# A change to a kernel

A Trainium2 kernel in raw Bass. Each change is traced through the code before it is run; then its result is given, and at the end why.

## The inputs

From the reference program:

~~~python
D_MODEL = 1024
BATCH = 1
SEQ = 256
DEPTH = 1
PLE_DIM = 256
GMLP_WIDTH = 1024
GMLP_GROUPS = 8
GMLP_CHUNK = 128
MOBA_HEADS = 8
MOBA_HEAD_DIM = 128
MOBA_WIDTH = MOBA_HEADS * MOBA_HEAD_DIM
MOBA_BLOCK = 256
MOBA_TOPK = 3
MOBA_QCHUNK = 32
REL_BUCKETS = 32
REL_MAX_DISTANCE = 1024
PEER_HEADS = 8
PEER_N_KEYS = 128
PEER_N_EXPERTS = PEER_N_KEYS * PEER_N_KEYS
PEER_TOPK = 16
PEER_KEY_DIM = 256
PEER_KEY_HALF = PEER_KEY_DIM // 2
PEER_TOK_CHUNK = 128
IN_WIDTHS = (GMLP_WIDTH, GMLP_WIDTH, MOBA_WIDTH, MOBA_WIDTH, MOBA_WIDTH, D_MODEL, D_MODEL)
IN_TOTAL = sum(IN_WIDTHS)
LN_EPS = 1e-5
NEG_INF = -1e30
_first_inputs = first_inputs
_narrow_inputs = first_inputs
DEPTH_2 = 2
N_MIXERS = 3
HEAD_DIM = 64
N_HEADS = D_MODEL // HEAD_DIM
D_FF = 4 * D_MODEL
ROPE_THETA = 10000.0
NORM_EPS = 1e-6
NEG_INF_2 = -1e30
NSA_KV_GROUPS = 4
NSA_CMP_LEN = 32
NSA_CMP_STRIDE = 16
NSA_CMP_HIDDEN = 4 * HEAD_DIM
NSA_SEL_LEN = 64
NSA_TOP_N = 16
NSA_WINDOW = 512
NSA_SEL_QBLOCK = 32
def setup_inputs(seed=0):
    out = dict(first_inputs(seed))
    for name, value in second_inputs(seed + 1).items():
        if name != "x":
            out[name + "_2"] = value
    for name, value in third_inputs(seed + 2).items():
        if name != "x":
            out[name + "_3"] = value
    return out
def setup_inputs(seed=0):
    import zlib
    import numpy as np
    out = dict(_drawn_inputs(seed))
    spreads = {}
    factors = {'norm_g_2': 8.0,
     'nsa_cmp_pos_2': 6.475,
     'fox_b_f_2': 3.433,
     'c_3': 3.462,
     'ada_w_3': 3.309,
     'ada_b_3': 8.0,
     'norm1_w_3': 8.0,
     'norm2_w_3': 8.0,
     'final_norm_w_3': 7.536,
     'm_w_in_3': 7.485,
     'm_i_bias_3': 24.396,
     'm_f_bias_3': 8.0,
     'm_conv_w_3': 8.0,
     'm_conv_b_3': 64.0,
     'm_norm_w_3': 8.0,
     'm_w_out_3': 7.55,
     'h_w_in_3': 6.355,
     'h_norm_w_3': 64.0,
     'h_w_out_3': 6.298,
     'ffn_w_gate_3': 6.019,
     'ffn_w_up_3': 5.619,
     'ffn_w_down_3': 5.657,
     'moe_router_3': 8.0,
     'moe_w_gate_3': 8.0,
     'moe_w_up_3': 7.524,
     'moe_w_down_3': 7.494}
    for name, (base, spread) in spreads.items():
        noise = np.random.default_rng([zlib.crc32(name.encode()), seed]).standard_normal(out[name].shape)
        drawn = base * np.exp(spread * noise) if base else spread * noise
        out[name] = jnp.asarray(drawn.astype(out[name].dtype))
    for name, factor in factors.items():
        out[name] = (out[name] * factor).astype(out[name].dtype)
    return out
~~~

## The kernel

This version passes the check below. Parts that the changes do not touch are left out, as marked.

~~~python
import math
from contextlib import ExitStack, contextmanager
import concourse.bass as bass
import numpy as np
from concourse import mybir
F32 = mybir.dt.float32
F32R = mybir.dt.float32r
BF16 = mybir.dt.bfloat16
U32 = mybir.dt.uint32
ALU = mybir.AluOpType
ACT = mybir.ActivationFunctionType
AX = mybir.AxisListType
P = 128
TOKENS = 256
TT = TOKENS // P
D = 1024
DK = D // P
CHUNK = 4096
RING = 4
WIDE = 512
NEG = -1e30
ALPHA = 2.0 ** 0.25
LN_EPS = 1e-5
RMS_EPS = 1e-6
# ... lines 25 to 31 left out
SLOTS = EXPERTS + EXTRA
# ... lines 33 to 144 left out
    bias = np.concatenate([toeplitz[:, :P, :P], toeplitz[:, P:, :]], 2).transpose(1, 0, 2).reshape(P, -1)
# ... lines 146 to 191 left out
    def __init__(self, eng, sem):
        self.eng, self.sem, self.n = eng, sem, 0
# ... lines 194 to 242 left out
    def wait(self, eng, c, turn=None):
# ... lines 244 to 250 left out
class Parts:
    SLOTS = 4
    def __init__(self, stream, kinds, hi, lo, high_ready, split, block_used):
        self.stream, self.hi, self.lo = stream, hi, lo
        self.high_ready, self.split, self.block_used = high_ready, split, block_used
        self.blocks = [(stream.taken + n, kind, q) for n, kind in enumerate(kinds) if kind != "." for q in range(4)]
        self.n_high = self.n_low = self.n_used = 0
# ... lines 258 to 283 left out
        c, _, q = self.blocks[b]
# ... lines 285 to 298 left out
def build(nc, d, widths, offsets):
    ctx = ExitStack()
    with ctx:
# ... lines 302 to 305 left out
        def sbuf(name, shape, dt=F32, mem=ctx):
            return mem.enter_context(buffer(name, shape, dt))
# ... lines 308 to 319 left out
        hT = sbuf("hT", [P, DK, TOKENS])
        n_cols = max(o + n for o, n in offsets["cols"].values())
        cols = sbuf("cols", [P, n_cols])
        ident = sbuf("ident", [P, P])
# ... lines 324 to 330 stand in the diff
        loaded = [ctx.enter_context(nc.semaphore(f"chunk_loaded_{i}")) for i in range(RING)]
        quarter_loaded = [ctx.enter_context(nc.semaphore(f"quarter_loaded_{i}")) for i in range(3)]
        used = ctx.enter_context(nc.semaphore("chunk_used"))
        row_used = ctx.enter_context(nc.semaphore("row_used"))
# ... lines 335 to 338 left out
        def col(name, n=0, rows=P):
            o = offsets["cols"][name][0] + n
            return cols[0:rows, o:o + 1]
# ... lines 342 to 345 left out
        def product_t(pe, rhs, blocks, at, ready, freed, banks=4):
# ... lines 347 to 360 left out
        def product_n(pe, lhsT, at, ready, freed, tiles=TT, k_tiles=DK):
# ... lines 362 to 375 left out
        PARTS = ("high_ready", "split", "block_used")
# ... lines 377 to 386 left out
        def parts_t(pe, weights, x_parts, at, ready, freed, x_ready=None):
# ... lines 388 to 404 left out
        def parts_n(pe, weights, x_parts, at, ready, freed, x_ready=None):
# ... lines 406 to 424 left out
        def bank_n(at, n=WIDE):
            return ps[:, 4 + 2 * (at % 2):6 + 2 * (at % 2), 0:n]
        ALL_T = [(n * P, P) for n in range(4)]
        def keep_warm(pe, n, bank):
            columns = ones[:].bitcast(BF16)
            for _ in range(n):
                pe.matmul(ps[:, bank, :], columns[:, 0:P], columns, start=True, stop=True, skip_group_check=True)
        def transposes(pe, src, ready, freed, blocks=DK, banks=4, first=0):
            for b in range(blocks):
# ... lines 434 to 437 left out
                last.then_inc(ready, 1)
        stats = sbuf("stats", [P, TT, 2, 6])
# ... lines 440 to 450 stand in the diff
        def halves(ap):
            return ap.rearrange("p (c n) -> p c n", c=2)
# ... lines 453 to 485 stand in the diff
# ... lines 486 to 497 left out
            dve.wait_ge(rstd_ready, 1)
            for t in range(TT):
                last = dve.scalar_tensor_tensor(out[:, t, :], y[:, t, :], rstd[:, t:t + 1], b, ALU.mult, ALU.add)
# ... lines 501 to 536 stand in the diff
                    else:
                        dve.wait_ge(self.act_hi, b // 2 + 1)
                        dve.tensor_tensor(self.parts[1][:, b, :], hT[:, b, :], self.parts[0][:, b, :],
                                          ALU.subtract).then_inc(self.ready, 1)
        with signals("x_loaded", "pool_step") as (x_loaded, pool_step), nc.Block() as block:
# ... lines 542 to 549 left out
            def _(pool):
# ... lines 551 to 556 stand in the diff
                pool.affine_select(out=ident[:], in_=ident[:], compare_op=ALU.not_equal, fill=1.0, base=0,
# ... lines 558 to 567 left out
        def mixers(mem):
# ... lines 569 to 581 left out
                def _(sp):
                    sp.dma_start(buf[:], d["mix"]).then_inc(params_loaded, 16)
                    stream.feed(sp, 10)
                    sp.dma_start(x[:], d["x"]).then_inc(x_loaded, 16)
                    sp.wait_ge(x_loaded, 16)
# ... lines 587 to 643 left out
                def _(sp):
                    sp.dma_start(buf_rel[:], d["rel"]).then_inc(rel_loaded, 16)
                    sp.wait_ge(rel_loaded, 16)
# ... lines 647 to 666 left out
                def _(pool):
                    for g in range(8):
                        pool.wait_ge(mixed_read, g + 1)
                        pool.tensor_tensor(uT[:, g, :], uT[:, g, :], gate[:, g % 2, :], ALU.mult).then_inc(gated, 1)
# ... lines 671 to 689 left out
            with signals("g_ready", "g_read", "t_ready", "t_read", "summed", "part_hi", "part_ready", "u_ready", *PARTS,
# ... lines 691 to 696 left out
                def _(sp):
                    stream.feed(sp, 8)
# ... lines 699 to 744 left out
                def _(pool):
                    for b in range(DK):
                        pool.wait_ge(t_read, DK + b + 1)
# ... lines 748 to 756 stand in the diff
                block = own.enter_context(nc.Block())
                @block.sync
                def _(sp):
                    sp.dma_start(buf_ln[:], d["ln1"]).then_inc(params_loaded, 16)
                    stream.feed(sp, 2)
# ... lines 762 to 771 left out
                def _(dve):
                    step = Chain(dve, dve_step)
                    weights.low(dve, 8)
                    for at in range(2):
                        dve.wait_ge(n_ready, at + 1)
                        for t in range(TT):
# ... lines 778 to 780 left out
                            if at == 1:
                                step(last)
                                dve.tensor_scalar(less_mean[:, t:t + 1], row_sum[:, t, 0:1], row_sum[:, t, 1:2], -1.0 / D,
                                                  ALU.add, ALU.mult).then_inc(mean_ready, 1)
# ... lines 785 to 798 stand in the diff
                act.wait_ge(turned, b + 1)
                act.activation(out[:, b, :], ps[:, b % 4, 0:TOKENS], ACT.Copy).then_inc(turned_read, 1)
        class HeadsT:
            SIGNALS = ("o_high_ready", "o_ready")
            def __init__(self, parts):
                self.parts = parts
            def begin(self, sems, mem):
                self.high_ready, self.ready = sems
            def turn(self, pe):
                pe.wait_ge(self.ready, 4)
            def high(self, act):
                for b in range(4):
                    act.activation(self.parts[0][:, 2 * b:2 * b + 2, :], ps[:, 4 + b, :].rearrange("p (k n) -> p k n", k=2),
                                   ACT.Copy).then_inc(self.high_ready, 1)
            def low(self, dve):
                for b in range(4):
                    dve.wait_ge(self.high_ready, b + 1)
                    o = slice(2 * b, 2 * b + 2)
                    dve.tensor_tensor(self.parts[1][:, o, :], ps[:, 4 + b, :].rearrange("p (k n) -> p k n", k=2),
                                      self.parts[0][:, o, :], ALU.subtract).then_inc(self.ready, 2)
            def operands(self, dve, weights):
# ... lines 820 to 827 stand in the diff
                    scored, scores_read, biased, exped, probs_ready, probs_turned, turned_copied, weighted, dve_step), \
                    ExitStack() as mem:
# ... lines 830 to 899 left out
        def feed_forward(kind, tiles, act_func, x_parts, gates=1, starts=True, stops=True, scale_by=None, work=None,
# ... lines 901 to 912 left out
            with signals("up_ready", "acted", "scaled_ready", "full_ready", "high_ready", "hidden_ready", "down_done",
# ... lines 914 to 1022 left out
                def _(act):
# ... lines 1024 to 1044 left out
                            split_down(j + 1, i)
# ... lines 1046 to 1056 stand in the diff
                        dve.wait_ge(up_hi_ready, later(j + 1, i))
                        dve.tensor_tensor(up_lo[:, j % 2, :], raw(j)[:, 0:n_up], up_hi[:, j % 2, :], ALU.subtract).then_inc(up_split, 1)
# ... lines 1059 to 1116 left out
                        step(j)
# ... lines 1118 to 1127 stand in the diff
            x_parts = token_parts(mem)
# ... lines 1129 to 1161 left out
                    def _(sp):
                        sp.dma_start(buf[:], d["peer"]).then_inc(params_loaded, 16)
                        stream.feed(sp, 7)
# ... lines 1165 to 1233 left out
                    def _(act):
                        for n in range(TT * groups // 4):
                            act.wait_ge(scored, n + 1)
                            act.activation(score[:, n // 4, n % 4 * 4:n % 4 * 4 + 4, :],
                                           ps[:, n % 4, :].rearrange("p (b n) -> p b n", b=4), ACT.Copy).then_inc(score_read, 1)
                    @block.gpsimd
                    def _(pool):
                        pool.iota(key_no[:], pattern=[[1, KEYS]], base=0, channel_multiplier=0,
                                  allow_small_or_imprecise_dtypes=True)
# ... lines 1243 to 1258 left out
                    def _(sp):
                        stream.feed(sp, len(SEARCH_CHUNKS))
                    @block.gpsimd
                    def _(pool):
                        pool.memset(cond_at[:], 0.0).then_inc(zeroed, 1)
                        pool.memset(one_at[:, 0:BAND - 1], 0.0)
                        pool.memset(one_at[:, BAND - 1:BAND], 1.0)
                        pool.memset(one_at[:, BAND:], 0.0)
# ... lines 1267 to 1343 left out
            with ExitStack() as dense:
# ... lines 1345 to 1353 left out
# ... lines 1354 to 1361 stand in the diff
                def _(sp):
                    for g in range(ADA_ROWS // BIAS_ROWS):
                        sp.dma_start(mod[g * BAND + ADA_ROWS:(g + 1) * BAND, :],
                                     d["ada"][g * BIAS_ROWS:(g + 1) * BIAS_ROWS, :]).then_inc(bias_loaded, 16)
                    sp.wait_ge(bias_loaded, 16 * (ADA_ROWS // BIAS_ROWS))
                @block.tensor
                def _(pe):
                    keep_warm(pe, 40, 0)
                @block.vector
                def _(dve):
                    step = Chain(dve, dve_step)
                    for t in range(TT):
# ... lines 1374 to 1388 stand in the diff
# ... lines 1389 to 1414 left out
                def _(sp):
                    stream.feed(sp, len(SPREAD_CHUNKS))
# ... lines 1417 to 1507 left out
        def early_down(acted_of, gates, work):
            full = work[:, 1]
            first = stream.taken
            with signals("full_ready", "high_ready", "hidden_ready", "down_done", "down_hi_ready", "down_split") as (
# ... lines 1512 to 1518 left out
                def _(sp):
                    stream.feed(sp, EARLY // 4)
# ... lines 1521 to 1561 left out
                def _(pe):
# ... lines 1563 to 1585 left out
# ... lines 1586 to 1598 stand in the diff
                if beside is not None:
                    beside.begin(sems[len(PARTS):])
# ... lines 1601 to 1603 left out
                    def _(sp):
                        stream.feed(sp, 2)
# ... lines 1606 to 1620 left out
                def _(act):
# ... lines 1622 to 1644 stand in the diff
                        mixer.operands(dve, weights)
                        dve.wait_ge(n_ready, 1)
                        dve.tensor_tensor(weighed_y[:, :, 0:WIDE], bank_n(0), spread(g[:, 0:WIDE], 1, TT), ALU.mult).then_inc(y_weighed, 1)
# ... lines 1648 to 1673 stand in the diff
            x_parts = token_parts(mem)
            with ExitStack() as mix:
# ... lines 1676 to 1688 left out
                with signals("params_loaded", "t_ready", "t_read", "n_ready", "n_read", "pool_step", "rot_made", "rotated", "with_sin",
# ... lines 1690 to 1695 left out
                    norm = PreNorm(lambda b: col("norm_g", b), x_parts, sems[len(PARTS):], own)
                    block = own.enter_context(nc.Block())
                    @block.sync
                    def _(sp):
                        sp.dma_start(buf[:], d["nsa"]).then_inc(params_loaded, 16)
                        stream.feed(sp, 6)
                        sp.wait_ge(params_loaded, 16)
                    @block.tensor
                    def _(pe):
# ... lines 1705 to 1737 left out
# ... lines 1738 to 1745 stand in the diff
# ... lines 1746 to 1755 left out
                    def _(dve):
# ... lines 1757 to 1783 left out
# ... lines 1784 to 1790 stand in the diff
# ... lines 1791 to 1827 left out
                    def _(sp):
                        stream.feed(sp, 2)
# ... lines 1830 to 1968 left out
                attention(16, scores, logits, lambda i, g, s: v_tok[:, s, of(i)[2], 2 * of(i)[0] + g, :], out,
# ... lines 1970 to 1976 stand in the diff
            x_parts = token_parts(mem)
            with ExitStack() as mix:
# ... lines 1979 to 1986 left out
                with signals("params_loaded", "t_ready", "t_read", "n_ready", "n_read", "act_step", "dve_step", "summed",
# ... lines 1988 to 1991 left out
                    norm = PreNorm(lambda b: col("norm_g", 2 * DK + b), x_parts, sems[len(PARTS):], own, xhat=v)
# ... lines 1993 to 2002 left out
                    def _(pe):
# ... lines 2004 to 2025 left out
# ... lines 2026 to 2033 stand in the diff
                                act.activation(forget[:, 0], ps[0:HEADS_B, 0, 0:TOKENS], ACT.Identity,
                                               bias=col("b_f", rows=HEADS_B)).then_inc(t_read, 1)
# ... lines 2036 to 2052 left out
                    def _(dve):
# ... lines 2054 to 2073 left out
                        for n in range(2):
                            dve.wait_ge(n_ready, n + 1)
# ... lines 2076 to 2082 stand in the diff
                        pool.affine_select(out=pick[:], in_=pick[:], compare_op=ALU.not_equal, fill=-1.0, base=0,
# ... lines 2084 to 2100 left out
                          lambda i, a: i % 2 == 0)
# ... lines 2102 to 2113 stand in the diff
                    gated_y = mixer.squares
# ... lines 2115 to 2121 left out
                    def _(pe):
                        beside.select(pe)
                if mixer is not None:
                    @block.sync
                    def _(sp):
                        stream.feed(sp, 2)
# ... lines 2128 to 2135 left out
                def _(act):
                    if mixer is not None:
# ... lines 2138 to 2142 left out
                        for c in range(2):
# ... lines 2144 to 2155 stand in the diff
                        mixer.operands(dve, weights)
# ... lines 2157 to 2174 left out
                    def _(sp):
                        sp.dma_start(*ahead).then_inc(ahead_loaded, 16)
                        sp.wait_ge(ahead_loaded, 16)
        class GateRows:
            SIGNALS = ("repeated", "repeated_read")
            def __init__(self, layer, gates):
                self.rows = [layer * 12 + piece * 2 + half for piece in (2, 5) for half in range(2)]
                self.gates = [gate[:, half * WIDE:half * WIDE + WIDE] for gate in gates for half in range(2)]
# ... lines 2183 to 2196 left out
            def __init__(self, shifts, gates, gain):
                super().__init__(0, gates)
                self.shifts, self.gain = shifts, gain
# ... lines 2200 to 2226 left out
            def __init__(self, o, gate, first_w, parts):
                self.o, self.gate, self.first_w, self.parts = o, gate, first_w, parts
# ... lines 2229 to 2280 left out
        def mlstm(mem, x_parts, normalise):
# ... lines 2282 to 2290 left out
            with ExitStack() as conv, signals(
# ... lines 2292 to 2317 left out
                def _(sp):
                    stream.feed(sp, 7)
                @block.tensor
                def _(pe):
# ... lines 2322 to 2363 left out
                    for p in range(n_pairs):
# ... lines 2365 to 2369 left out
                        for h in (2 * p, 2 * p + 1):
                            pe.wait_ge(near_ready, h + 1)
                            pe.wait_ge(far_ready, h + 1)
                            for b in range(3):
                                last = pe.transpose(ps[:, 2 + h % 2, b * P:b * P + P], probs[h][:, b * P:b * P + P], ident[:])
                            last.then_inc(probs_turned, 1)
# ... lines 2376 to 2383 stand in the diff
                        if at in (4, 5):
                            act.activation(gate_t[:, at - 4], ps[lanes, at % 4, 0:TOKENS], ACT.Identity,
                                           bias=col("i_bias" if at == 4 else "f_bias", rows=HEADS_C)).then_inc(t_read, 1)
# ... lines 2387 to 2500 left out
                            dve.tensor_scalar(o, o, total[:, h, 0:1], None, ALU.mult).then_inc(near_ready, 1)
# ... lines 2502 to 2508 stand in the diff
            return HeadNorm(v, out_gate, 0, x_parts)
        def hgrn2(mem, normalise):
# ... lines 2511 to 2538 left out
            with own, signals("t_ready", "t_read", "n_ready", "n_read", "g_copied", "act_step", "dve_step", "diff_ready", "exped",
# ... lines 2540 to 2548 left out
                def _(sp):
                    stream.feed(sp, 8)
                @block.tensor
                def _(pe):
                    norm.turn(pe)
                    at = 0
                    for _ in range(4):
                        at = parts_t(pe, weights, x_parts, at, t_ready, t_read, norm.ready if at == 0 else None)
                    for n in range(4):
# ... lines 2558 to 2565 stand in the diff
# ... lines 2566 to 2588 left out
                def _(dve):
# ... lines 2590 to 2624 left out
# ... lines 2625 to 2631 stand in the diff
# ... lines 2632 to 2748 left out
        def mixture(normalise, scratch):
            with signals("logits_ready", "nat_ready", "nat_high", "nat_split", "shares_ready", "exped", "assigned_ready", "ranked",
# ... lines 2751 to 3068 left out
                def _(act):
# ... lines 3070 to 3116 left out
                    for g in range(tiles):
# ... lines 3118 to 3132 left out
                        if g + 1 < tiles:
# ... lines 3134 to 3139 stand in the diff
                    step = Chain(pool, pool_step)
                    pool.iota(number[:], pattern=[[1, EXPERTS]], base=0, channel_multiplier=0, allow_small_or_imprecise_dtypes=True)
                    pool.iota(position, pattern=[[1, P]], base=1, channel_multiplier=0, allow_small_or_imprecise_dtypes=True)
# ... lines 3143 to 3149 stand in the diff
                fox(own, buf_end)
# ... lines 3151 to 3172 left out
# ... lines 3173 to 3188 stand in the diff
                def _(sp):
                    for t in range(TT):
                        sp.wait_ge(normed, t + 1)
                        sp.dma_start(d["out"][:, t, :], x[:, t, :]).then_inc(stored, 16)
                    sp.wait_ge(stored, 16 * TT)
# ... lines 3194 to 3204 left out
    for section, parts in _param_layout(a).items():
# ... lines 3206 to 3224 left out
~~~

## The check

Each version is built for the chip and then run in the instruction-level simulator with its race detector on. The run must end, and the outputs must be finite and agree with the reference within bounds. A version can fail by a data race, a semaphore race, a deadlock, NaN or inf, wrong values, a read of memory that it has not written, or a refusal by the build. The simulator fills memory that was never written with NaN and refuses most reads of bytes that still belong to an earlier tile.

## Change 1, to the kernel above

~~~diff
--- before.py
+++ after.py
@@ -324,7 +324,8 @@
         ones = sbuf("ones", [P, TOKENS])
         mask = sbuf("mask", [P, TRI])
         eps_ln = sbuf("eps_ln", [P, 1])
-        minus_half = sbuf("minus_half", [P, 16])
+        eps_rms = sbuf("eps_rms", [P, 1])
+        minus_half = sbuf("minus_half", [P, TT])
         mod = sbuf("mod", [P, WIDE])
         band_row = sbuf("band_row", [P, BAND])
         ps = ctx.enter_context(nc.psum_tensor("ps", [P, 8, WIDE], F32))
@@ -440,11 +441,11 @@
         moments = sbuf("moments", [P, TT, 2])
         squares = sbuf("squares", [P, TT, 2])
         x_squares = sbuf("x_squares", [P, TT, 2])
-        x_square_parts = [1]
         row_sum = sbuf("row_sum", [P, TT, 2])
         less_mean = sbuf("less_mean", [P, TT])
         root_of_one = sbuf("root_of_one", [P, 1])
         spare = sbuf("spare", [P, TT])
+        x_root, y_root, first_half = moments[:, :, 0], moments[:, :, 1], spare
         rstd = sbuf("rstd", [P, TT])
         def y_banks(t):
             return ps[:, 4 + 2 * t:6 + 2 * t, :]
@@ -453,33 +454,33 @@
         def power(pool, var_ready, rstd_ready):
             pool.wait_ge(var_ready, 1)
             pool.tensor_tensor(rstd[:], spare[:], minus_half[:, 0:TT], ALU.pow).then_inc(rstd_ready, 1)
-        def token_powers(pool, var_ready, rstd_ready):
-            for t in range(TT):
-                pool.wait_ge(var_ready, t + 1)
-                pool.tensor_tensor(rstd[:, t:t + 1], spare[:, t:t + 1], minus_half[:, 0:1], ALU.pow).then_inc(rstd_ready, 1)
+        def warm_root(act):
+            act.activation(root_of_one[:], ones[:, 0:1], ACT.Sqrt)
+        def invert(dve, root, rooted, t, inverted):
+            dve.wait_ge(rooted, t + 1)
+            dve.reciprocal(rstd[:, t:t + 1], root[:, t:t + 1]).then_inc(inverted, 1)
+            dve.wait_ge(inverted, t + 1)
         def mean_square(act, out, of, to):
             return act.activation(out, of, ACT.Square, scale=D ** -0.5, accum_out=to)
-        def variance(dve, sums, t, parts):
-            if parts == 2:
-                return dve.tensor_scalar(spare[:, t:t + 1], sums[:, t, 0:1], sums[:, t, 1:2], RMS_EPS, ALU.add, ALU.add)
-            return dve.tensor_scalar(spare[:, t:t + 1], sums[:, t, 0:1], RMS_EPS, None, ALU.add)
-        def square_x(act, x_ready, junk, t):
+        def square_x(act, x_ready, junk, t, x_squared):
             act.wait_ge(x_ready, t + 1)
-            mean_square(act, junk[:, t, :], x[:, t, :], x_squares[:, t, 0:1])
-        def center(act, mean_ready, junk, squared):
+            mean_square(act, junk[:, t, :], x[:, t, :], x_squares[:, t, 0:1]).then_inc(x_squared, 1)
+            act.wait_ge(x_squared, t + 1)
+            act.activation(x_root[:, t:t + 1], x_squares[:, t, 0:1], ACT.Sqrt, bias=eps_rms[:])
+        def center(act, mean_ready, junk, squared, rooted):
             for t in range(TT):
                 act.wait_ge(mean_ready, t + 1)
                 act.activation(junk(t), halves(x[:, t, :]), ACT.Square, bias=less_mean[:, t:t + 1],
                                accum_out=squares[:, t, 0:1]).then_inc(squared, 1)
-        def norm_rows(dve, z, g, b, mean_ready, squared, var_ready, rstd_ready, weighed, normed):
+                act.wait_ge(squared, t + 1)
+                act.activation(y_root[:, t:t + 1], squares[:, t, 0:1], ACT.Sqrt, scale=1.0 / D, bias=eps_ln[:]).then_inc(rooted, 1)
+        def norm_rows(dve, z, g, b, mean_ready, rooted, inverted, weighed, normed):
             for t in range(TT):
                 dve.wait_ge(mean_ready, t + 1)
                 dve.scalar_tensor_tensor(z[:, t, :], x[:, t, :], less_mean[:, t:t + 1], g, ALU.add, ALU.mult).then_inc(weighed, 1)
-                dve.wait_ge(squared, t + 1)
-                dve.tensor_scalar(spare[:, t:t + 1], squares[:, t, 0:1], 1.0 / D, LN_EPS, ALU.mult, ALU.add).then_inc(var_ready, 1)
             for t in range(TT):
+                invert(dve, y_root, rooted, t, inverted)
                 dve.wait_ge(weighed, t + 1)
-                dve.wait_ge(rstd_ready, t + 1)
                 dve.scalar_tensor_tensor(x[:, t, :], z[:, t, :], rstd[:, t:t + 1], b, ALU.mult, ALU.add).then_inc(normed, 1)
         def layer_norm(dve, step, y, g, b, out, var_ready, rstd_ready, between=lambda n: None):
             for t in range(TT):
@@ -501,36 +502,43 @@
                 between(2 + t)
             return last
         class PreNorm:
-            SIGNALS = ("x_var_ready", "x_rstd_ready", "x_scaled", "x_turned", "x_turned_read", "x_act_hi",
-                       "x_part_hi", "x_part_ready")
-            def __init__(self, gain, x_parts, sems, mem, bias=None, xhat=None):
-                self.gain, self.bias, self.parts = gain, bias, x_parts
-                (self.var_ready, self.rstd_ready, self.scaled, self.turned, self.turned_read, self.act_hi,
-                 self.part_hi, self.ready) = sems
+            SIGNALS = ("x_inverted", "x_scaled", "x_turned", "x_turned_read", "x_act_hi", "x_part_hi", "x_part_ready")
+            def __init__(self, gain, x_parts, sems, mem, bias=None, xhat=None, whole=True):
+                self.gain, self.parts, self.whole = gain, x_parts, whole
+                self.bias = (lambda b: 0.0) if bias is None else bias
+                self.inverted, self.scaled, self.turned, self.turned_read, self.act_hi, self.part_hi, self.ready = sems
                 self.xhat = sbuf("xhat", [P, TT, D], mem=mem) if xhat is None else xhat
+            def turned_block(self, b):
+                return ps[:, b, 0:TOKENS]
             def scale(self, dve):
+                dve.reciprocal(rstd[:], x_root[:]).then_inc(self.inverted, 1)
+                dve.wait_ge(self.inverted, 1)
                 for t in range(TT):
-                    variance(dve, x_squares, t, x_square_parts[0]).then_inc(self.var_ready, 1)
+                    dve.tensor_scalar(self.xhat[:, t, :], x[:, t, :], rstd[:, t:t + 1], None, ALU.mult).then_inc(self.scaled, 1)
+            def turn(self, pe):
+                keep_warm(pe, 7, 0)
                 for t in range(TT):
-                    dve.wait_ge(self.rstd_ready, t + 1)
-                    dve.tensor_scalar(self.xhat[:, t, :], x[:, t, :], rstd[:, t:t + 1], None, ALU.mult).then_inc(self.scaled, 1)
-            def power(self, pool):
-                token_powers(pool, self.var_ready, self.rstd_ready)
-            def turn(self, pe):
-                keep_warm(pe, 11, 0)
-                pe.wait_ge(self.scaled, TT)
-                transposes(pe, self.xhat, self.turned, self.turned_read, first=4)
+                    pe.wait_ge(self.scaled, t + 1)
+                    for b in range(DK):
+                        last = pe.transpose(self.turned_block(b)[:, t * P:t * P + P], self.xhat[:, t, b * P:b * P + P], ident[:])
+                        if t == TT - 1:
+                            last.then_inc(self.turned, 1)
             def columns(self, act):
                 for b in range(DK):
                     act.wait_ge(self.turned, b + 1)
-                    bias = 0.0 if self.bias is None else self.bias(b)
-                    if b % 2 == 0 and self.parts is not None:
-                        act.activation(self.parts[0][:, b, :], ps[:, 4 + b % 4, 0:TOKENS], ACT.Identity, scale=self.gain(b),
-                                       bias=bias).then_inc(self.act_hi, 1)
-                    act.activation(hT[:, b, :], ps[:, 4 + b % 4, 0:TOKENS], ACT.Identity, scale=self.gain(b),
-                                   bias=bias).then_inc(self.turned_read, 1)
+                    if self.parts is not None and (not self.whole or b % 2 == 0):
+                        act.activation(self.parts[0][:, b, :], self.turned_block(b), ACT.Identity, scale=self.gain(b),
+                                       bias=self.bias(b)).then_inc(self.act_hi, 1)
+                    if self.whole:
+                        act.activation(hT[:, b, :], self.turned_block(b), ACT.Identity, scale=self.gain(b),
+                                       bias=self.bias(b)).then_inc(self.turned_read, 1)
             def split(self, dve):
                 for b in range(DK):
+                    if not self.whole:
+                        dve.wait_ge(self.act_hi, b + 1)
+                        dve.scalar_tensor_tensor(self.parts[1][:, b, :], self.turned_block(b), self.gain(b), self.parts[0][:, b, :],
+                                                 ALU.mult, ALU.subtract).then_inc(self.ready, 1)
+                        continue
                     dve.wait_ge(self.turned_read, b + 1)
                     if b % 2:
                         split_block(dve, hT, self.parts, b, self.part_hi, self.ready, b // 2)
@@ -551,6 +559,8 @@
                 step = Chain(pool, pool_step)
                 pool.memset(ones[:], 1.0)
                 pool.memset(minus_half[:], -0.5)
+                pool.memset(eps_ln[:], LN_EPS)
+                pool.memset(eps_rms[:], RMS_EPS)
                 pool.memset(mask[:], 0.0)
                 pool.memset(band_row[:], 0.0)
                 step(pool.memset(ident[:], 0.0))
@@ -748,9 +758,9 @@
                         pool.tensor_tensor(mT[:, b, :], mT[:, b, :], part_b[:, b, :], ALU.add).then_inc(summed, 1)
             projections.close()
             buf_ln, p = params("ln1", mem)
-            with signals("params_loaded", "n_ready", "n_read", "mean_ready", "squared", "var_ready", "rstd_ready", "dve_step",
+            with signals("params_loaded", "n_ready", "n_read", "mean_ready", "squared", "rooted", "inverted", "dve_step",
                          "weighed", "normed", "turned", "turned_read", *PARTS) as (
-                    params_loaded, n_ready, n_read, mean_ready, squared, var_ready, rstd_ready, dve_step,
+                    params_loaded, n_ready, n_read, mean_ready, squared, rooted, inverted, dve_step,
                     weighed, normed, turned, turned_read, *sems), ExitStack() as own:
                 weights = weight_parts("nn", sems, own)
                 z = hT[:].rearrange("p k n -> p (k n)").rearrange("p (t n) -> p t n", t=TT)
@@ -785,14 +795,13 @@
                             elif t == TT - 1:
                                 last.then_inc(n_read, 1)
                     dve.wait_ge(params_loaded, 16)
-                    norm_rows(dve, z, p["g"], p["b"], mean_ready, squared, var_ready, rstd_ready, weighed, normed)
-                @block.gpsimd
-                def _(pool):
-                    token_powers(pool, var_ready, rstd_ready)
+                    norm_rows(dve, z, p["g"], p["b"], mean_ready, rooted, inverted, weighed, normed)
                 @block.scalar
                 def _(act):
+                    weights.high(act, 4)
+                    warm_root(act)
                     weights.high(act, 8)
-                    center(act, mean_ready, lambda t: ps[:, 2 * t:2 * t + 2, :], squared)
+                    center(act, mean_ready, lambda t: ps[:, 2 * t:2 * t + 2, :], squared, rooted)
                     copy_turned(act, hT, turned, turned_read)
         def copy_turned(act, out, turned, turned_read):
             for b in range(DK):
@@ -820,8 +829,6 @@
                 weights.low(dve, 1)
                 self.low(dve)
                 weights.low(dve, 8)
-            def power(self, pool):
-                pass
         def attention(n, scores, logits, values, out, fresh, gate=None):
             with signals("scored", "scores_read", "biased", "exped", "probs_ready", "probs_turned", "turned_copied", "weighted",
                          "dve_step") as (
@@ -1046,11 +1053,13 @@
                     split_up(0)
                     if norm is not None:
                         norm.columns(act)
+                        act.activation(root_of_one[:], ones[:, 0:1], act_func)
                     split_up(1)
                     split_down(0)
                     run(act, step, tiles - 2)
                     for j in range(tiles - 2, tiles):
                         step(j)
+                    warm_root(act)
                 @block.vector
                 def _(dve):
                     def split_up(j, i=None):
@@ -1118,10 +1127,6 @@
                     if rows is not None:
                         dve.wait_ge(rows_summed, (len(LATE_ROWS) + 3) // 4)
                         dve.tensor_tensor(mod[:], mod[:], ps[:, 2, :], ALU.add)
-                if norm is not None:
-                    @block.gpsimd
-                    def _(pool):
-                        norm.power(pool)
         def peer(mem):
             expert = sbuf("expert", [P, 3, TOKENS], mem=mem)
             key_no = sbuf("key_no", [P, KEYS], mem=mem)
@@ -1354,8 +1359,8 @@
                 row_sums = sbuf("row_sums", [P, 4, WIDE], mem=dense)
                 feed_forward("peer", KEYS - EARLY, ACT.Gelu, x_parts, scale_by=gates, starts=False, work=work, ahead=(buf_2[:], d["ln2"]),
                              rows=(lambda k: cond_at[:, k, BAND - 1:BAND], one_at, row_sums))
-            with signals("bias_loaded", "mean_ready", "squared", "var_ready", "rstd_ready", "weighed", "normed", "dve_step") as (
-                    bias_loaded, mean_ready, squared, var_ready, rstd_ready, weighed, normed, dve_step), \
+            with signals("bias_loaded", "mean_ready", "squared", "rooted", "inverted", "weighed", "normed", "x_squared", "dve_step") as (
+                    bias_loaded, mean_ready, squared, rooted, inverted, weighed, normed, x_squared, dve_step), \
                     buffer("junk", [P, TT, D]) as junk, nc.Block() as block:
                 z = hT[:].rearrange("p k n -> p (k n)").rearrange("p (t n) -> p t n", t=TT)
                 @block.sync
@@ -1374,15 +1379,12 @@
                         o = halves(x[:, t, :])
                         step(dve.scalar_tensor_tensor(o, o, 1.0, y_banks(t), ALU.mult, ALU.add, accum_out=row_sum[:, t, 0:1]))
                         dve.tensor_scalar(less_mean[:, t:t + 1], row_sum[:, t, 0:1], -1.0 / D, None, ALU.mult).then_inc(mean_ready, 1)
-                    norm_rows(dve, z, p["g"], p["b"], mean_ready, squared, var_ready, rstd_ready, weighed, normed)
+                    norm_rows(dve, z, p["g"], p["b"], mean_ready, rooted, inverted, weighed, normed)
                 @block.scalar
                 def _(act):
-                    center(act, mean_ready, lambda t: halves(junk[:, t, :]), squared)
+                    center(act, mean_ready, lambda t: halves(junk[:, t, :]), squared, rooted)
                     for t in range(TT):
-                        square_x(act, normed, junk, t)
-                @block.gpsimd
-                def _(pool):
-                    token_powers(pool, var_ready, rstd_ready)
+                        square_x(act, normed, junk, t, x_squared)
         def load_gates(act, gates, slot, group):
             src = kept_gates.rearrange("b p (g n) -> b p g n", n=GROUP * SPAN)
             src = src[:, :, group, :] if type(group) is int else src[:, :, bass.ds(group, 1), :].rearrange("b p a n -> b p (a n)")
@@ -1586,13 +1588,12 @@
                     stream.taken += EARLY // 4
                     stream.pending = False
         def post_norm(g, mixer=None, beside=None):
-            with signals("n_ready", "n_read", "squared", "var_ready", "rstd_ready", "y_weighed", "x_ready", *PARTS,
+            with signals("n_ready", "n_read", "squared", "rooted", "inverted", "y_weighed", "x_ready", "x_squared", *PARTS,
                          *(mixer.SIGNALS if mixer else ()), *(beside.SIGNALS if beside else ())) as (
-                    n_ready, n_read, squared, var_ready, rstd_ready, y_weighed, x_ready, *sems), ExitStack() as own:
-                square_parts, first_weighed = (1, 0) if mixer is None else (2, 1)
+                    n_ready, n_read, squared, rooted, inverted, y_weighed, x_ready, x_squared, *sems), ExitStack() as own:
+                first_weighed = 0 if mixer is None else 1
                 weighed_y = sbuf("weighed_y", [P, TT, D], mem=own)
                 junk = sbuf("junk", [P, TT, D], mem=own)
-                x_square_parts[0] = 1
                 if mixer is not None:
                     weights = weight_parts("nn", sems[:len(PARTS)], own)
                     mixer.begin(sems[len(PARTS):], own)
@@ -1622,23 +1623,31 @@
                     if mixer is not None:
                         weights.high(act, 2)
                         mixer.high(act)
+                        weights.high(act, 4)
+                        warm_root(act)
                         weights.high(act, 8)
                         act.wait_ge(y_weighed, 1)
                         for t in range(TT):
-                            mean_square(act, junk[:, t, 0:WIDE], bank_n(0)[:, t, :], squares[:, t, 0:1])
+                            mean_square(act, junk[:, t, 0:WIDE], bank_n(0)[:, t, :], squares[:, t, 0:1]).then_inc(squared, 1)
+                        act.wait_ge(squared, TT)
+                        act.activation(first_half[:], squares[:, :, 0], ACT.Identity, bias=eps_rms[:]).then_inc(squared, 1)
                         act.wait_ge(n_ready, 2)
                     for t in range(TT):
                         if t == 1:
                             act.wait_ge(y_weighed, first_weighed + 1)
                         if mixer is not None:
-                            last = mean_square(act, junk[:, t, WIDE:], bank_n(1)[:, t, :], squares[:, t, 1:2])
+                            mean_square(act, junk[:, t, WIDE:], bank_n(1)[:, t, :], squares[:, t, 1:2]).then_inc(squared, 1)
+                            act.wait_ge(squared, TT + 2 + t)
+                            last = act.activation(y_root[:, t:t + 1], squares[:, t, 1:2], ACT.Sqrt, bias=first_half[:, t:t + 1])
                         else:
-                            last = mean_square(act, halves(junk[:, t, :]), y_banks(t), squares[:, t, 0:1])
-                        last.then_inc(squared, 1)
+                            mean_square(act, halves(junk[:, t, :]), y_banks(t), squares[:, t, 0:1]).then_inc(squared, 1)
+                            act.wait_ge(squared, t + 1)
+                            last = act.activation(y_root[:, t:t + 1], squares[:, t, 0:1], ACT.Sqrt, bias=eps_rms[:])
+                        last.then_inc(rooted, 1)
                     for t in range(TT):
                         if beside is not None:
                             beside.keep(act, t)
-                        square_x(act, x_ready, junk, t)
+                        square_x(act, x_ready, junk, t, x_squared)
                 @block.vector
                 def _(dve):
                     if mixer is not None:
@@ -1648,26 +1657,20 @@
                         dve.wait_ge(n_ready, 2)
                     for t in (1, 0):
                         if t == 0:
-                            dve.wait_ge(squared, 1)
-                            variance(dve, squares, 0, square_parts).then_inc(var_ready, 1)
+                            dve.wait_ge(squared, 1 if mixer is None else TT + 2)
                         if mixer is not None:
                             last = dve.tensor_tensor(weighed_y[:, t, WIDE:], bank_n(1)[:, t, :], g[:, WIDE:], ALU.mult)
                         else:
                             last = dve.tensor_tensor(halves(weighed_y[:, t, :]), y_banks(t), halves(g), ALU.mult)
                         last.then_inc(y_weighed, 1)
-                    dve.wait_ge(squared, 2)
-                    variance(dve, squares, 1, square_parts).then_inc(var_ready, 1)
                     dve.wait_ge(y_weighed, first_weighed + TT)
                     for t in range(TT):
-                        dve.wait_ge(rstd_ready, t + 1)
+                        invert(dve, y_root, rooted, t, inverted)
                         dve.scalar_tensor_tensor(x[:, t, :], weighed_y[:, t, :], rstd[:, t:t + 1], x[:, t, :], ALU.mult,
                                                  ALU.add).then_inc(x_ready, 1)
-                @block.gpsimd
-                def _(pool):
-                    if mixer is not None:
-                        mixer.power(pool)
-                    token_powers(pool, var_ready, rstd_ready)
-                    if beside is not None:
+                if beside is not None:
+                    @block.gpsimd
+                    def _(pool):
                         beside.gains(pool)
         def nsa(mem):
             buf, p = params("nsa", mem)
@@ -1738,8 +1741,9 @@
                         product_n(pe, hT, 1, n_ready, n_read)
                     @block.scalar
                     def _(act):
+                        weights.high(act, 2)
+                        norm.columns(act)
                         weights.high(act, 4)
-                        norm.columns(act)
                         for at in range(16):
                             weights.high(act, at + 4)
                             out = qk[:, at, :] if at < n_rope else v_cmp_t[:, at - n_rope, :]
@@ -1784,7 +1788,6 @@
                         dve.tensor_copy(branch[:].rearrange("p t h a -> p t (h a)"), bank_n(1, 48))
                     @block.gpsimd
                     def _(pool):
-                        norm.power(pool)
                         step = Chain(pool, pool_step)
                         pool.memset(rot[:], 0.0)
                         pool.memset(shift[:], 0.0)
@@ -1970,7 +1973,7 @@
                           lambda i, g: False, gate=gate)
                 post_norm(p["post1"], mixer=HeadsT(x_parts))
             feed_forward("relu2", MLP_TILES, ACT.Relu, x_parts,
-                         normalise=lambda *place: PreNorm(lambda b: col("norm_g", DK + b), x_parts, *place))
+                         normalise=lambda *place: PreNorm(lambda b: col("norm_g", DK + b), x_parts, *place, whole=False))
             post_norm(p["post2"])
         def fox(mem, buf_end):
             buf, p = params("fox", mem)
@@ -2026,8 +2029,9 @@
                         parts_n(pe, weights, x_parts, 1, n_ready, n_read)
                     @block.scalar
                     def _(act):
+                        weights.high(act, 2)
+                        norm.columns(act)
                         weights.high(act, 4)
-                        norm.columns(act)
                         for at in range(n_t):
                             act.wait_ge(t_ready, at + 1)
                             if at == 4:
@@ -2076,7 +2080,6 @@
                             dve.tensor_copy(v[:, :, n * WIDE:n * WIDE + WIDE], bank_n(n)).then_inc(n_read, 1)
                     @block.gpsimd
                     def _(pool):
-                        norm.power(pool)
                         step = Chain(pool, pool_step)
                         pool.wait_ge(norm.ready, DK)
                         step(pool.memset(pick[:], 0.0))
@@ -2102,12 +2105,11 @@
                 biases.close()
                 post_norm(p["post1"], mixer=HeadsT(x_parts))
             feed_forward("relu2", MLP_TILES, ACT.Relu, x_parts,
-                         normalise=lambda *place: PreNorm(lambda b: col("norm_g", 3 * DK + b), x_parts, *place))
+                         normalise=lambda *place: PreNorm(lambda b: col("norm_g", 3 * DK + b), x_parts, *place, whole=False))
         def add_gated(gate, mixer=None, beside=None, ahead=None):
-            with signals("n_ready", "n_read", "y_gated", "x_ready", "ahead_loaded", *PARTS, *(mixer.SIGNALS if mixer else ()),
+            with signals("n_ready", "n_read", "y_gated", "x_ready", "x_squared", "ahead_loaded", *PARTS, *(mixer.SIGNALS if mixer else ()),
                          *(beside.SIGNALS if beside else ())) as (
-                    n_ready, n_read, y_gated, x_ready, ahead_loaded, *sems), ExitStack() as own:
-                x_square_parts[0] = 1 if mixer is None else 2
+                    n_ready, n_read, y_gated, x_ready, x_squared, ahead_loaded, *sems), ExitStack() as own:
                 if mixer is not None:
                     weights = weight_parts("nn", sems[:len(PARTS)], own)
                     mixer.begin(sems[len(PARTS):], own)
@@ -2144,12 +2146,18 @@
                             o = slice(c * WIDE, c * WIDE + WIDE)
                             for t in range(TT):
                                 act.wait_ge(x_ready, 1 if c == 0 else 2 + t)
-                                mean_square(act, gated_y[:, t, o], x[:, t, o], x_squares[:, t, c:c + 1])
+                                mean_square(act, gated_y[:, t, o], x[:, t, o], x_squares[:, t, c:c + 1]).then_inc(x_squared, 1)
+                                if c == 1:
+                                    act.wait_ge(x_squared, TT + 2 + t)
+                                    act.activation(x_root[:, t:t + 1], x_squares[:, t, 1:2], ACT.Sqrt, bias=first_half[:, t:t + 1])
+                            if c == 0:
+                                act.wait_ge(x_squared, TT)
+                                act.activation(first_half[:], x_squares[:, :, 0], ACT.Identity, bias=eps_rms[:]).then_inc(x_squared, 1)
                         return
                     for t in range(TT):
                         if beside is not None:
                             beside.keep(act, t)
-                        square_x(act, x_ready, gated_y, t)
+                        square_x(act, x_ready, gated_y, t, x_squared)
                 @block.vector
                 def _(dve):
                     if mixer is not None:
@@ -2376,8 +2384,9 @@
                     values(n_pairs - 1)
                 @block.scalar
                 def _(act):
+                    weights.high(act, 2)
+                    norm.columns(act)
                     weights.high(act, 4)
-                    norm.columns(act)
                     act.wait_ge(pad_ready, 1)
                     for at in range(DK + 2):
                         act.wait_ge(t_ready, at + 1)
@@ -2502,7 +2511,6 @@
                 @block.gpsimd
                 def _(pool):
                     step = Chain(pool, pool_step)
-                    norm.power(pool)
                     step(pool.memset(pick[:], 0.0))
                     pool.affine_select(out=pick[:], in_=pick[:], compare_op=ALU.not_equal, fill=1.0, base=0,
                                        pattern=[[-1, HEADS_C], [0, P]], channel_multiplier=1).then_inc(pick_ready, 1)
@@ -2558,8 +2566,9 @@
                         parts_n(pe, weights, x_parts, n, n_ready, n_read)
                 @block.scalar
                 def _(act):
+                    weights.high(act, 2)
+                    norm.columns(act)
                     weights.high(act, 4)
-                    norm.columns(act)
                     for at in range(16):
                         out, func = (qT, ACT.Silu) if at < 8 else (log_f, ACT.Copy)
                         weights.high(act, at + 4)
@@ -2625,7 +2634,6 @@
                     keep(3)
                 @block.gpsimd
                 def _(pool):
-                    norm.power(pool)
                     pool.memset(k_dec[0][:, :, P:TOKENS], 0.0)
                     pool.memset(q_dec[0][:, :, 0:P], 0.0)
             with ExitStack() as att:
@@ -3134,6 +3142,7 @@
                             silu(g + 1)
                         if g + 3 < tiles:
                             up_high_of(g + 3, 1)
+                    warm_root(act)
                     slot_y_high(SLOTS - 1)
                 @block.gpsimd
                 def _(pool):
@@ -3143,7 +3152,6 @@
                     step(pool.memset(sooner, 1.0))
                     pool.affine_select(out=sooner, in_=sooner, compare_op=ALU.is_ge, fill=0.0, base=-1,
                                        pattern=[[1, P]], channel_multiplier=-1).then_inc(tables_ready, 1)
-                    norm.power(pool)
         def second_and_third(mem):
             buf_end, p_end = params("end", mem)
             with ExitStack() as own:
@@ -3173,16 +3181,12 @@
             mixture(lambda *place: norm(3, None, *place), buf_end)
             buf_last, p_last = params("last", mem)
             add_gated(gate(3), ahead=(buf_last[:], d["last"]))
-            with signals("var_ready", "rstd_ready", "normed", "stored") as (var_ready, rstd_ready, normed, stored), nc.Block() as block:
-                @block.gpsimd
-                def _(pool):
-                    token_powers(pool, var_ready, rstd_ready)
+            with signals("inverted", "normed", "stored") as (inverted, normed, stored), nc.Block() as block:
                 @block.vector
                 def _(dve):
+                    dve.reciprocal(rstd[:], x_root[:]).then_inc(inverted, 1)
+                    dve.wait_ge(inverted, 1)
                     for t in range(TT):
-                        variance(dve, x_squares, t, x_square_parts[0]).then_inc(var_ready, 1)
-                    for t in range(TT):
-                        dve.wait_ge(rstd_ready, t + 1)
                         dve.scalar_tensor_tensor(x[:, t, :], x[:, t, :], rstd[:, t:t + 1], p_last["norm_w"], ALU.mult,
                                                  ALU.mult).then_inc(normed, 1)
                 @block.sync
~~~

### Trace

Step 1, the diff in order.
- Constants: `eps_rms` [P,1] is new; `minus_half` shrinks from 16 columns to `TT` = 2.
- `x_root`, `y_root` become views of `moments`; `first_half` is `spare`.
- `token_powers` and `variance` go; `warm_root` and `invert` arrive; `square_x`, `center`, `norm_rows` change signature.
- `PreNorm`: 7 signals for 8, banks 0 to 7 for 4 to 7, token-major transposes, `whole` flag.
- Init: memsets of `eps_ln`, `eps_rms`.
- ln1, peer end, `post_norm`, `add_gated`, final norm: semaphores `rooted`, `inverted`, `x_squared`.
- `feed_forward`, mixture: table warmers, no Pool power.
- nsa, fox, mlstm, hgrn2: `weights.high(act, 2)` before `norm.columns`, `norm.power` removed; relu2 norms take `whole=False`.

Step 2, new names. `eps_ln[:]` and `eps_rms[:]` are memset on Pool in the init block, beside `ones`, and are read by ScalarE only in later blocks. `x_root[:, t:t + 1]` is one fp32 element per partition, legal as output, input or scalar. SBUF shrinks by 56 - 4 = 52 bytes before padding.

Step 3, tuple counts. `post_norm` has 8 fixed names on both sides; `add_gated` 6; ln1 12; peer end 9; final 3. `PreNorm.SIGNALS` has 7 entries and `begin` unpacks 7. The lists at the call sites that contain it are partly left out, though the starred `sems[len(PARTS):]` follows the tuple.

Step 4, is `minus_half` still wide enough? The printed use is `minus_half[:, 0:TT]` in `power`, which fits 2 columns. The removed use was `0:1`. A user of 16 columns, such as a head norm, could stand in left-out lines; the printed lines show none.

Step 5, `center` and `norm_rows`. For t=0 the Square increments `squared` to 1, `act.wait_ge(squared, t + 1)` holds the Sqrt until the accumulator output has landed, then `rooted` is 1. t=1 gives 2 and 2. VectorE waits for `rooted` before the reciprocal, then for `inverted`, so the scalar pointer is not read stale. The trn2 warning about a same-engine [P,1] result read by the next instruction (VectorE page of the Trainium skill) is met. Does overwriting x race the Square reading x? `rooted` t+1 follows that Square, which closes it; the VectorE read of x is covered by `weighed`.

Step 6, `post_norm` with a mixer. First halves: `squared` 1, 2; wait 2; Identity into `first_half`, 3. Second half t=0: 4, wait `TT + 2 + t` = 4; t=1: 5, wait 5. Both waits also cover the Identity at 3. VectorE takes t=1 on bank 7 while ScalarE squares t=0 on bank 6. Before VectorE touches bank 6 it waits `squared` >= 4; before ScalarE touches bank 7 it waits `y_weighed` >= 2, raised by VectorE's t=1. No cycle: neither of the two first halves depends on the other's second. Final `y_weighed` is 1 + 2 = 3, equal to `first_weighed + TT`.

Step 7, `post_norm` without a mixer. ScalarE t=0 reads banks 4 and 5, VectorE t=1 reads 6 and 7; the crossing waits are `squared` >= 1 and `y_weighed` >= 1. The t=1 Square makes 2 and waits 2. The junk rows rewritten by `square_x` come after those waits on the same rows.

Step 8, `add_gated` with a mixer. `x_squared` runs 1, 2, wait 2, Identity 3, then 4 with wait 4, 5 with wait 5. Without a mixer `square_x` waits 1 then 2. Every increment comes from ScalarE, so no wait can be met by a foreign increment. `first_half` shares bytes with `spare`; the printed VectorE users of `spare` were in `variance` and `norm_rows`, now gone. Whether a mixer's left-out code writes it at that moment is not visible.

Step 9, does `x_root` survive until its reader? It is column 0 of `moments`; `y_root` is column 1, so `post_norm` writing y_root leaves it alone. The next reader is `PreNorm.scale` or the final block, past the end of the block that wrote it. Layer-norm writers of `moments` lie in the mixers and peer part, ahead of the first x_root write as far as shown.

Step 10, `PreNorm.turn`. `keep_warm(pe, 7, 0)` then transposes, all on bank 0 in PE program order. t=0 fills columns 0 to 127 of banks 0 to 7 after `scaled` 1; t=1 fills 128 to 255 and raises `turned` to b+1. A later `start` clears bits, not data (PSUM page of the Trainium skill), so the first half stays. No bank repeats, so no freed wait is needed. ScalarE on bank b starts only after bank b's last transpose; PE is then on b+1 or later.

Step 11, may the following matmuls overwrite a bank still being read? The products use banks `at % 4`, which now overlap. Their body is left out; calls pass `norm.ready`, and `weights.high(act, at + 4)` consumes one weight quarter per output block, which suggests output block outside, k inside. Then at=0 writes bank 0 at `ready` >= 1. For whole=True that follows `turned_read` 1, after both ScalarE reads of bank 0. Block at=1 begins after all 8 k, hence after all banks were read. The mixture and feed-forward bank choices are left out.

Step 12, `whole=False`. ScalarE writes parts[0] and raises `act_hi`; VectorE waits b+1, reads bank b and parts[0], writes parts[1], raises `ready` to 8 at the end. One PSUM input, legal. ScalarE is by then on bank b+1. `turned_read` is never raised, and the printed waiter is skipped by `continue`. hT is not filled, and these feed-forwards take `x_parts`.

Step 13, reordering `weights.high`. ScalarE now does 2 quarters, then waits `turned`. That needs only PE, which needs `scaled` from VectorE. A deadlock would need VectorE to wait for more than 2 high quarters before `norm.scale`; that order is left out. `columns` itself waits for nothing from `split`.

Step 14, removed Pool blocks. The waits gone are on `var_ready` only; the memsets of `rot`, `pick`, `k_dec` did not rely on them, since that wait came before xhat was even written. `root_of_one` is never read, and the ScalarE queue alone writes it.

Step 15, weighing. No printed line fails. The riskiest access is the transposed block in banks 0 to 3 beside the next product, closed as far as visible by the `norm.ready` wait. The remaining doubts are an unseen 16-column user of `minus_half` and the VectorE order against `high(act, 2)`. The forecast is that the version passes.

Verdict before the run: it passes the check (chance of passing: 77 in 100).

### Result

The version passed the check. It also gave the right result on a Trainium2 chip.

## Why change 1 passed

A near version failed with a data race:

~~~text
PsumBankConflict: PSUM bank conflict (core 0): Activation READ(ps) and the earlier DVE READ(ps) both use PSUM bank 6, partitions 0-31, and nothing orders them: the earlier instruction is DVE instruction #1660 and engine Activation is only synchronized with DVE instructions through #1658.
Prior Instruction I-14273 : DVE TensorTensor out=[dt.float32@weighed_y_set+512:[[2048, 128], [1, 512]]] in=[dt.float32@ps_set+3072:[[4096, 128], [1, 512]], dt.float32@params_nsa_set+1408:[[2944, 128], [1, 512]]] op=AluOpType.mult  update:S[y_weighed_18]++1
[cut]
~~~

From that version to this one:

~~~diff
--- before.py
+++ after.py
@@ -1657,4 +1657,6 @@
                         dve.wait_ge(n_ready, 2)
                     for t in (1, 0):
+                        if t == 0:
+                            dve.wait_ge(squared, 1 if mixer is None else TT + 2)
                         if mixer is not None:
                             last = dve.tensor_tensor(weighed_y[:, t, WIDE:], bank_n(1)[:, t, :], g[:, WIDE:], ALU.mult)
~~~

Where it could most easily have broken is the crossing of two PSUM readers in `post_norm` with a mixer. VectorE multiplies `bank_n(1)` in the order t=1 (bank 7), t=0 (bank 6), while ScalarE squares t=0 (bank 6), then t=1 (bank 7). The PSUM page of the Trainium skill counts reads against reads as a collision on one bank and quadrant, so each crossing needs a semaphore.

ScalarE's crossing is held by `act.wait_ge(y_weighed, first_weighed + 1)`, value 2. VectorE's is held by `dve.wait_ge(squared, 1 if mixer is None else TT + 2)`. With a mixer that is 4: two first-half squares, one Identity into `first_half`, then the t=0 second-half square of bank 6.

The near version lacks that line. Its message names DVE #1660, reading `ps_set+3072` (6 × 512, bank 6) and writing `weighed_y_set+512`, the t=0 second half. Activation's read of bank 6 is known to be ordered only after DVE through #1658. The message does not print the Activation instruction; it is likely the t=0 second-half `mean_square`. The value matters too: with a mixer, 1 would already be met by the first half's square (not run).

The trace in hindsight. The forecast was right. Step 6 decided it: it traced banks 6 and 7 in both orders and counted `squared` to 4 at the bank-6 square. The near version fails at exactly that crossing, although step 15 ranked the transposed banks as riskier.

Step 10 says "No bank repeats". False: each of the 8 banks is written at t=0 and at t=1, and bank 0 by `keep_warm` too. No freed wait is needed because within that turn the reader waits for `turned`, raised only at t=1.

Step 3 says `begin` unpacks the 7 `PreNorm` signals. The printed class unpacks them in `__init__`; the count of 7 is right.

Step 11 guessed the product loop order; steps 3, 4, 8, 9 and 13 left doubts over left-out lines. The pass settles, for the simulated run, that no unpacking error, missing `minus_half` column or deadlock from `high(act, 2)` occurs; the unseen reasons remain unread.

To carry over. When two engines read the same PSUM banks in opposite orders, check that each has a wait before it crosses, and recount the wait's value when a change adds increments to that semaphore.
